# Attention scores computed for a pair of heads in one three-bank PSUM tile, with a new query split layout and PSUM banks moved between pools

A Trainium2 kernel in Tile, reviewed for correctness before it was run.

## The reference

~~~python
import jax, jax.numpy as jnp
from jax import lax
import numpy as np
D_MODEL = 1024
BATCH = 1
SEQ = 2048
DEPTH = 2
CHUNK = 64
MIX_WIDTH = D_MODEL
ATT_HEADS = 8
ATT_HEAD_DIM = 64
ATT_WIDTH = ATT_HEADS * ATT_HEAD_DIM
LEFT_CHUNKS = 8
BAND = (LEFT_CHUNKS + 1) * CHUNK
REL_CLIP = 256
RET_HEADS = 4
RET_HEAD_DIM = 128
RET_WIDTH = RET_HEADS * RET_HEAD_DIM
SPLIT_WIDTHS = (ATT_WIDTH, ATT_WIDTH, ATT_WIDTH, ATT_WIDTH,
                RET_WIDTH, RET_WIDTH, RET_WIDTH, RET_WIDTH)
IN_WIDTH = sum(SPLIT_WIDTHS)
EPS = 1e-6
ROPE_BASE = 10000.0
NEG_INF = -1e30
kernel_name = "hybrid_chunked_attn_retention"
def rms_norm(x, gain=None):
    xf = x.astype(jnp.float32)
    y = xf * lax.rsqrt(jnp.mean(xf * xf, axis=-1, keepdims=True) + EPS)
    if gain is not None:
        y = y * gain.astype(jnp.float32)
    return y.astype(x.dtype)
def rotary_tables(positions, dim):
    inv_freq = 1.0 / (ROPE_BASE ** jnp.linspace(0.0, 1.0, dim // 2, dtype=jnp.float32))
    ang = positions.astype(jnp.float32)[:, None] * inv_freq[None, :]
    return jnp.cos(ang), jnp.sin(ang)
def apply_rotary(t, cos, sin):
    t1, t2 = jnp.split(t, 2, axis=-1)
    c = cos[None, :, None, :]
    s = sin[None, :, None, :]
    return jnp.concatenate([t1 * c - t2 * s, t1 * s + t2 * c], axis=-1)
def chunked_rel_attention(q, k, v, rel_bias):
    b, s, h, dh = q.shape
    nc = s // CHUNK
    qc = q.astype(jnp.float32).reshape(b, nc, CHUNK, h, dh)
    pad = ((0, 0), (LEFT_CHUNKS * CHUNK, 0), (0, 0), (0, 0))
    kp = jnp.pad(k.astype(jnp.float32), pad).reshape(b, nc + LEFT_CHUNKS, CHUNK, h, dh)
    vp = jnp.pad(v.astype(jnp.float32), pad).reshape(b, nc + LEFT_CHUNKS, CHUNK, h, dh)
    kb = jnp.concatenate([kp[:, j:j + nc] for j in range(LEFT_CHUNKS + 1)], axis=2)
    vb = jnp.concatenate([vp[:, j:j + nc] for j in range(LEFT_CHUNKS + 1)], axis=2)
    scores = jnp.einsum("bnqhd,bnkhd->bnhqk", qc, kb) * (dh ** -0.5)
    q_off = jnp.arange(CHUNK)[:, None] + LEFT_CHUNKS * CHUNK
    k_off = jnp.arange(BAND)[None, :]
    dist = q_off - k_off
    bias = rel_bias.astype(jnp.float32)[:, jnp.clip(dist, -REL_CLIP, REL_CLIP) + REL_CLIP]
    key_pos = (jnp.arange(nc)[:, None] - LEFT_CHUNKS) * CHUNK + k_off
    valid = (key_pos >= 0)[None, :, None, None, :]
    scores = jnp.where(valid, scores + bias[None, None], NEG_INF)
    p = jax.nn.softmax(scores, axis=-1)
    out = jnp.einsum("bnhqk,bnkhd->bnqhd", p, vb)
    return out.reshape(b, s, h * dh)
def chunkwise_retention(q, k, v, cos, sin):
    b, s, h, dk = q.shape
    dv = v.shape[-1]
    nc = s // CHUNK
    q = apply_rotary(q.astype(jnp.float32), cos, sin)
    k = apply_rotary(k.astype(jnp.float32), cos, sin) * (dk ** -0.5)
    v = v.astype(jnp.float32)
    log_g = jnp.log1p(-jnp.exp2(-5.0 - jnp.arange(h, dtype=jnp.float32)))
    idx = jnp.arange(CHUNK, dtype=jnp.float32)
    intra_decay = jnp.exp(jnp.abs(idx[:, None] - idx[None, :])[None] * log_g[:, None, None])
    k_decay = jnp.exp((CHUNK - 1 - idx)[None, :] * log_g[:, None])
    q_decay = jnp.exp((idx + 1.0)[None, :] * log_g[:, None])
    chunk_decay = jnp.exp(CHUNK * log_g)
    qc = q.reshape(b, nc, CHUNK, h, dk)
    kc = k.reshape(b, nc, CHUNK, h, dk)
    vc = v.reshape(b, nc, CHUNK, h, dv)
    att = jnp.einsum("bnihd,bnjhd->bnhij", qc, kc) * intra_decay[None, None]
    o_intra = jnp.einsum("bnhij,bnjhe->bnihe", att, vc)
    kv = jnp.einsum("bnjhd,hj,bnjhe->bnhde", kc, k_decay, vc)
    def step(state, kv_n):
        return state * chunk_decay[None, :, None, None] + kv_n, state
    _, states = lax.scan(step, jnp.zeros((b, h, dk, dv), jnp.float32), jnp.moveaxis(kv, 1, 0))
    states = jnp.moveaxis(states, 0, 1)
    o_inter = jnp.einsum("bnihd,hi,bnhde->bnihe", qc, q_decay, states)
    o = rms_norm(o_intra + o_inter)
    return o.reshape(b, s, h * dv)
def hybrid_layer(x, norm_gain, w_in, w_out, rel_bias, cos, sin):
    b, s, _ = x.shape
    hn = rms_norm(x, norm_gain)
    proj = hn @ w_in.astype(hn.dtype)
    cuts = list(np.cumsum(SPLIT_WIDTHS)[:-1])
    aq, ak, av, ag, rq, rk, rv, rg = jnp.split(proj, cuts, axis=-1)
    ya = chunked_rel_attention(aq.reshape(b, s, ATT_HEADS, ATT_HEAD_DIM),
                               ak.reshape(b, s, ATT_HEADS, ATT_HEAD_DIM),
                               av.reshape(b, s, ATT_HEADS, ATT_HEAD_DIM), rel_bias)
    yr = chunkwise_retention(rq.reshape(b, s, RET_HEADS, RET_HEAD_DIM),
                             rk.reshape(b, s, RET_HEADS, RET_HEAD_DIM),
                             rv.reshape(b, s, RET_HEADS, RET_HEAD_DIM), cos, sin)
    y = jnp.concatenate([ya * jax.nn.silu(ag.astype(jnp.float32)),
                         yr * jax.nn.silu(rg.astype(jnp.float32))], axis=-1).astype(x.dtype)
    return x + y @ w_out.astype(x.dtype)
def setup_inputs(seed: int = 0) -> dict:
    key = jax.random.key(seed)
    kx, kg, ki, ko, kb, kf = jax.random.split(key, 6)
    x = jax.random.normal(kx, (BATCH, SEQ, D_MODEL), jnp.float32)
    positions = jnp.arange(SEQ, dtype=jnp.int32)
    norm_gain = 1.0 + 0.02 * jax.random.normal(kg, (DEPTH, D_MODEL), jnp.float32)
    w_in = jax.random.normal(ki, (DEPTH, D_MODEL, IN_WIDTH), jnp.float32) * D_MODEL ** -0.5
    w_out = jax.random.normal(ko, (DEPTH, MIX_WIDTH, D_MODEL), jnp.float32) * MIX_WIDTH ** -0.5
    rel_bias = 0.1 * jax.random.normal(kb, (DEPTH, ATT_HEADS, 2 * REL_CLIP + 1), jnp.float32)
    final_gain = 1.0 + 0.02 * jax.random.normal(kf, (D_MODEL,), jnp.float32)
    return {"x": x, "positions": positions, "norm_gain": norm_gain, "w_in": w_in,
            "w_out": w_out, "rel_bias": rel_bias, "final_gain": final_gain}
def reference(x, positions, norm_gain, w_in, w_out, rel_bias, final_gain):
    cos, sin = rotary_tables(positions, RET_HEAD_DIM)
    for layer in range(DEPTH):
        x = hybrid_layer(x, norm_gain[layer], w_in[layer], w_out[layer], rel_bias[layer], cos, sin)
    return rms_norm(x, final_gain)
_drawn_inputs = setup_inputs
def setup_inputs(seed=0):
    import zlib
    import numpy as np
    out = dict(_drawn_inputs(seed))
    spreads = {}
    factors = {'rel_bias': 8.0, 'final_gain': 2.703}
    for name, (base, spread) in spreads.items():
        noise = np.random.default_rng([zlib.crc32(name.encode()), seed]).standard_normal(out[name].shape)
        drawn = base * np.exp(spread * noise) if base else spread * noise
        out[name] = __import__('jax').numpy.asarray(drawn.astype(out[name].dtype))
    for name, factor in factors.items():
        out[name] = (out[name] * factor).astype(out[name].dtype)
    return out
~~~

## The kernel before

This version passed the check below.

Parts that the change does not touch are left out, as marked.

~~~python
from contextlib import ExitStack
import concourse.bass as bass
import concourse.tile as tile
from concourse import mybir
from concourse.masks import make_identity
from concourse._compat import with_exitstack
F16 = mybir.dt.float16
BF16 = mybir.dt.bfloat16
F32 = mybir.dt.float32
I32 = mybir.dt.int32
AF = mybir.ActivationFunctionType
ALU = mybir.AluOpType
AX = mybir.AxisListType
PSUM = bass.MemoryType.PSUM
DRAM = bass.MemoryType.DRAM
P = 128
EPS = 1e-6
HALF_PI = 1.5707963267948966
RELW = 767
NEG = -1e20
LN_PSC = 10 * 0.6931471805599453
@with_exitstack
def hybrid_trunk(ctx: ExitStack, tc: tile.TileContext, x, pos, gain, gcol, w_in, w_out, rel, fgain,
                 invf, dmask, dcol, out):
    nc = tc.nc
    SEQ, D = x.shape
    DEPTH = w_in.shape[0]
    KT = D // P
    NT = SEQ // P
    NS = SEQ // 512
    NSW = 4
    act, dve, pool, pe, sp = nc.scalar, nc.vector, nc.gpsimd, nc.tensor, nc.sync
    E = mybir.EngineType
    ctx.enter_context(tc.manual_schedule(engines={E.PE, E.Activation, E.DVE, E.Pool}))
    cp = ctx.enter_context(tc.tile_pool(name="cp", bufs=1))
    b1 = ctx.enter_context(tc.tile_pool(name="b1", bufs=1))
    b2 = ctx.enter_context(tc.tile_pool(name="b2", bufs=2))
    b3 = ctx.enter_context(tc.tile_pool(name="b3", bufs=3))
    hp = ctx.enter_context(tc.tile_pool(name="hp", bufs=NS))
    w4 = ctx.enter_context(tc.tile_pool(name="w4", bufs=3))
    gp = ctx.enter_context(tc.tile_pool(name="gp", bufs=5))
    dp = ctx.enter_context(tc.tile_pool(name="dp", bufs=1, space=DRAM))
    psD = ctx.enter_context(tc.tile_pool(name="psD", bufs=2, space=PSUM))
    psS = ctx.enter_context(tc.tile_pool(name="psS", bufs=1, space=PSUM))
    psR = ctx.enter_context(tc.tile_pool(name="psR", bufs=4, space=PSUM))
    quarter = cp.tile([P, 1], F32, tag="warm", name="quarter")
    pool.memset(quarter, HALF_PI)
    rdc = cp.tile([P, 4], F32, tag="rdc", name="rdc")
    act.activation(rdc[:, 0:1], quarter, AF.Sin)
    ones = cp.tile([P, 1], BF16, tag="ones", name="ones")
    pool.memset(ones, 1.0)
    ident = cp.tile([P, P], F32, tag="ident", name="ident")
    make_identity(nc, ident)
    mhalf = cp.tile([P, 1], F32, tag="mhalf", name="mhalf")
    pool.memset(mhalf, -0.5)
    invf_sb = cp.tile([P, 1], F32, tag="invf", name="invf_sb")
    gsb = cp.tile([P, DEPTH * KT], F32, tag="gsb", name="gsb")
    dcs = cp.tile([P, 12], F32, tag="dcs", name="dcs")
    y_d = [dp.tile([P, D], F32, tag=f"y_d{t}", name=f"y_d{t}") for t in range(NT)]
    x_d = [dp.tile([P, D], F32, tag=f"x_d{t}", name=f"x_d{t}") for t in range(NT)]
    tab_d = [dp.tile([2, P, 512], F32, tag=f"tab{n}", name=f"tab{n}") for n in range(NS)]
    TWO_PI = 6.283185307179586
    P1 = TWO_PI * 4096.0
    PA, PB, PC, PD = 25600.0, 134.0, 1.921875, 84.0 / 16384.0
    PE_ = P1 - PA - PB - PC - PD
    QA = 6.28125
    QB = round((TWO_PI - QA) * 2.0 ** 21) / 2.0 ** 21
    QC = TWO_PI - QA - QB
    MAGIC = 12582912.0
    PI_CL = 3.14159250259399414
    def tables(ns, wk):
# ... lines 72 to 80 left out
        def rnd(dst, src, mul):
            dve.tensor_scalar(dst, src, mul, MAGIC, op0=ALU.mult, op1=ALU.add)
            dve.tensor_scalar(dst, dst, -MAGIC, None, op0=ALU.add)
        act.activation(ang, pi, AF.Copy, scale=invf_sb[:, 0:1])
        yield
        rnd(k, ang, 1.0 / P1)
# ... lines 87 to 94 left out
        for kk, c in ((k2, QA), (k, PD), (k2, QB), (k, PE_), (k2, QC)):
            mulsub(ang, kk, c)
            yield
        dve.tensor_scalar(ang, ang, PI_CL, -PI_CL, op0=ALU.min, op1=ALU.max)
        yield
        dve.scalar_tensor_tensor(out=k, in0=ang, scalar=-1.0, in1=ang, op0=ALU.mult, op1=ALU.max)
        yield
        act.activation(r, ang, AF.Sin)
        act.activation(k2, k, AF.Sin, scale=-1.0, bias=quarter[:, 0:1])
        yield
        act.activation(ang, r, AF.Copy, scale=-1.0)
        yield
        def store(i, n, hf):
            sl = slice(hf * 64, hf * 64 + 64)
            cs = slice(hf * 256, hf * 256 + 256)
            ws = slice(i * 256, i * 256 + 256)
            sp.dma_start(tab_d[n][0, 0:64, cs], k2[sl, ws])
            sp.dma_start(tab_d[n][0, 64:128, cs], k2[sl, ws])
            sp.dma_start(tab_d[n][1, 0:64, cs], ang[sl, ws])
            sp.dma_start(tab_d[n][1, 64:128, cs], r[sl, ws])
            if hf == 1:
                tab_done.add(n)
# ... lines 117 to 121 left out
    TAB_STEPS = 18
    class St:
        pass
    def norm_scale(sq, nm, ig=None, k=14):
        e = b2.tile([P, 1], I32, tag="p2e", name=f"e{nm}")
        s = b2.tile([P, 1], I32, tag="p2s", name=f"s{nm}", bufs=8)
        i = b2.tile([P, 1], I32, tag="p2i", name=f"i{nm}", bufs=12)
        dve.tensor_scalar(e, sq.bitcast(I32), 24, 23, op0=ALU.logical_shift_right, op1=ALU.logical_shift_left)
        dve.tensor_scalar(s, e, -1.0, float((190 + k) << 23), op0=ALU.mult, op1=ALU.add)
        dve.tensor_scalar(i, e, float((64 - k) << 23), None, op0=ALU.add)
        if ig is not None:
            dve.tensor_tensor(i.bitcast(F32), i.bitcast(F32), ig, op=ALU.mult)
        return s.bitcast(F32), i.bitcast(F32)
    gains = {}
    def gain_load(l):
        g = gains.setdefault(l, St())
        g.b = cp.tile([P, D], F32, tag="gb", name=f"gb{l}")
        sp.dma_start(g.b, gain[l:l + 1, :].to_broadcast([P, D]))
    def gain_scale(l):
        g = gains.setdefault(l, St())
        small = lambda tag, w=1, t=F32: b2.tile([P, w], t, tag=tag, name=f"{tag}{l}", bufs=1)
        m, gk = small("gsq", KT), small("gsk", KT)
        ss, i2, e2 = small("gss"), small("gs2", 1, I32), small("gs3", 1, I32)
        raw = gsb[:, l * KT:(l + 1) * KT]
        dve.tensor_tensor_reduce(out=m, in0=raw, in1=raw, scale=1.0, scalar=0.0, op0=ALU.mult, op1=ALU.add, accum_out=ss)
        mb = lowp(ss, f"g{l}")
        yield
        s_, i_ = norm_scale(allsum(mb, f"g{l}", 2.0 ** -60), f"g{l}", None, -1)
        g.i = b2.tile([P, 1], F32, tag="gi", name=f"gi{l}")
# ... lines 151 to 153 left out
        dve.tensor_tensor(gk, gk, gk, op=ALU.mult)
        dve.tensor_tensor_reduce(out=m, in0=gk, in1=gk, scale=1.0, scalar=0.0, op0=ALU.mult, op1=ALU.add, accum_out=ss)
        mb = lowp(ss, f"h{l}")
        yield
# ... lines 158 to 162 left out
        g.m = b2.tile([P, 1], F32, tag="gm", name=f"gm{l}")
        g.e = b2.tile([P, 1], F32, tag="ge", name=f"ge{l}")
        g.s = b2.tile([P, 1], I32, tag="gv", name=f"gv{l}", bufs=1)
# ... lines 166 to 171 left out
    def mul_cols(tag, a, b, c, nm, bufs=3):
        t_ = b2.tile([P, 1], F32, tag=tag, name=f"{tag}{nm}", bufs=bufs)
        act.activation(t_, a, AF.Copy, scale=c)
        if b is not None:
            act.activation(t_, t_, AF.Copy, scale=b[:, 0:1])
        return t_
    hT = {}
    ring = {}
    def squares(xt, nm, junk):
        ss = b2.tile([P, 1], F32, tag="ss", name=f"ss{nm}", bufs=4)
        act.activation(junk, xt, AF.Square, accum_out=ss)
        return ss
    def rms_of(ss, m, e, nm):
        dve.tensor_scalar(ss, ss, m, e, op0=ALU.mult, op1=ALU.add)
        rs = b2.tile([P, 1], F32, tag="rs", name=f"rs{nm}", bufs=4)
        pool.tensor_tensor(rs, ss, mhalf, op=ALU.pow)
        return rs
    def hT_of(l, n):
        if (l, n) not in hT:
            hT[l, n] = (hp.tile([P, KT, 512], F16, tag="hTh", name=f"hTh{l}_{n}"),
                        hp.tile([P, KT, 512], F16, tag="hTl", name=f"hTl{l}_{n}"))
        return hT[l, n]
    def row_pair(nm):
        return (b2.tile([P, 1280], F16, tag="sc", name=f"rh{nm}")[:, 0:D],
                b2.tile([P, 1280], F16, tag="pq", name=f"rl{nm}")[:, 0:D])
    def rows_hi(rows, xt, s_=None):
        act.activation(rows[0], xt, AF.Copy, scale=1.0 if s_ is None else s_[:, 0:1])
    def rows_lo(rows, xt, s_=None):
        if s_ is None:
# ... lines 201 to 206 left out
    class Tok:
# ... lines 208 to 210 left out
        def sq(self):
            self.ss = b2.tile([P, 1], F32, tag="ss", name=f"ss{self.nm}", bufs=4)
# ... lines 213 to 219 left out
        def tr(self):
            self.pt = []
            for h in range(2):
                pt = psR.tile([P, KT // 2, P], F32, tag="small", name=f"pt{self.nm}_{h}")
                for kt in range(KT // 2):
                    c = (h * KT // 2 + kt) * P
                    pe.transpose(pt[:, kt, :], self.x[:, c:c + P], ident)
                self.pt.append(pt)
        def hi(self):
            if self.rows:
                self.rw = (self.rows[:, 0:D], self.rows[:, D:2 * D])
                act.activation(self.rw[0], self.x, AF.Copy)
                return
            for h in range(2):
                act.activation(self.hh[:, h * KT // 2:(h + 1) * KT // 2, :], self.pt[h], AF.Copy,
                               scale=gains[0].s[:, 0:1])
        def lo(self):
            if self.rows:
                dve.tensor_tensor(self.rw[1], self.x, self.rw[0], op=ALU.subtract)
                return
            for h in range(2):
                ks = slice(h * KT // 2, (h + 1) * KT // 2)
                dve.scalar_tensor_tensor(out=self.hl[:, ks, :], in0=self.pt[h], scalar=gains[0].s[:, 0:1],
                                         in1=self.hh[:, ks, :], op0=ALU.mult, op1=ALU.subtract)
        def dma(self):
            transpose_rows(self.rw, self.hh, self.hl)
    TSEC = (0, 1, 4, 5)
    VSEC = (2, 6, 3, 7)
    def load_sec(src, nm, halves=False):
        v = src.rearrange("(k p) c -> p k c", p=P)
        if not halves:
            st = w4.tile([P, KT, P], F32, tag="w4", name=f"st{nm}")
# ... lines 252 to 254 left out
        st = [b2.tile([P, 3 - i, 512], F16, tag=("rot2", "rot3")[i], name=f"st{nm}_{i}") for i in range(2)]
# ... lines 256 to 260 left out
    def sumsq(sts, nm, dst):
        m1 = b2.tile([P, len(sts)], F32, tag="m1", name=f"m1{nm}", bufs=4)
# ... lines 263 to 267 left out
    def lowp(m1, nm):
        mb = b2.tile([P, 1], BF16, tag="mb", name=f"mb{nm}", bufs=4)
        dve.tensor_copy(mb, m1)
        return mb
    def allsum(mb, nm, lo=2.0 ** -60, ps=None):
        if ps is None:
            ps = psR.tile([P, 512], F32, tag="small", name=f"ms{nm}")
        pe.matmul(ps[:, 0:1], ones.to_broadcast([P, P]), mb, start=True, stop=True)
        m2 = b2.tile([P, 1], F32, tag="m2", name=f"m2{nm}")
# ... lines 277 to 289 left out
    def T_units(g, iv, nm, j):
        if j == 1:
            g.c = mul_cols("c", iv[0], iv[1], 2.0 ** 9, nm)
            g.nc = mul_cols("nc", g.c, None, -1.0, nm)
            g.ci = b2.tile([P, 1], F32, tag="ci", name=f"ci{nm}", bufs=3)
# ... lines 295 to 298 left out
    class Sections:
        def __init__(self, l, s, g, halves=False):
            g.msk = b2.tile([P, P], F32, tag="msk", name=f"msk{l}_{s}")
# ... lines 302 to 306 left out
            g.h = b3.tile([P, 4, KT, P], F16, tag="wh", name=f"wh{self.nm}")
            g.l = b3.tile([P, 4, KT, P], F16, tag="wl", name=f"wl{self.nm}")
# ... lines 309 to 311 left out
        def square(self, j):
            nm = f"{self.nm}{j}"
            self.sq[j] = lowp(sumsq(self.sts[j], nm, self.g.h[:, j]), nm)
        def scale(self, j):
            nm = f"{self.nm}{j}"
            self.sv[j], self.iv[j] = norm_scale(allsum(self.sq[j], nm), nm, gains[self.l].i)
        def split(self, j):
# ... lines 319 to 321 left out
            T_units(g, iv, nm, j)
    def prep_T(l, s, g, halves=False, w=None):
        w = w or Sections(l, s, g, halves)
        if (l, s) == (0, 1):
# ... lines 326 to 353 left out
    def V_units(l, s, g, iv, nm):
# ... lines 355 to 364 left out
        dve.tensor_scalar(g.re, g.re, EPS, 2.0 ** -120, op0=ALU.mult, op1=ALU.max)
        dve.tensor_scalar(g.re, g.re, 2.0 ** 120, None, op0=ALU.min)
        g.ra = mul_cols("ra", gk, dcs[:, 8 + s:9 + s], 1.0, nm)
        yield
    def prep_V(l, s, g):
        nm = f"V{l}_{s}"
        g.vh = b3.tile([P, KT, 512], F16, tag="wh", name=f"wh{nm}")
        g.vl = b3.tile([P, KT, 512], F16, tag="wl", name=f"wl{nm}")
# ... lines 373 to 377 left out
        def sq(j):
            return sumsq(sts[j], f"{nm}{j}", g.vh[:, :, j * P:(j + 1) * P])
        def cv(j, s_):
            return convert(sts[j], g.vh[:, :, j * P:(j + 1) * P], g.vl[:, :, j * P:(j + 1) * P], s_)
        def rest(k):
            for _ in range(k):
# ... lines 384 to 413 left out
    def prep_V_next(l, g):
        nm = f"V{l}_0"
        src = [w_in[l, :, VSEC[j] * 512:VSEC[j] * 512 + P] for j in range(4)]
        sts = [load_sec(src[j], f"{nm}{j}", True) for j in range(2)]
        yield
        for j in (2, 3):
            st = b2.tile([P, KT, P], F32, tag="q", name=f"st{nm}{j}")
# ... lines 421 to 423 left out
        g.vh = b3.tile([P, KT, 512], F16, tag="wh", name=f"wh{nm}")
        g.vl = b3.tile([P, KT, 512], F16, tag="wl", name=f"wl{nm}")
# ... lines 426 to 440 left out
    def prep_Omax(l, go):
        nm = f"O{l}"
        mm = b2.tile([P, 1], F32, tag="omax", name=f"omax{nm}")
# ... lines 444 to 463 left out
        go.os = b2.tile([P, 1], F32, tag="o_s", name=f"o_s{l}")
        go.oi = b2.tile([P, 1], F32, tag="o_i", name=f"o_i{l}")
# ... lines 466 to 468 left out
    def prep_O(l, c, g, go):
        nm = f"O{l}_{c}"
        g.vh = b3.tile([P, KT, 512], F16, tag="wh", name=f"wh{nm}")
        g.vl = b3.tile([P, KT, 512], F16, tag="wl", name=f"wl{nm}")
# ... lines 473 to 480 left out
    NH = 4 * 2 * DEPTH
    rel_d = dp.tile([NH, RELW + 1], F32, tag="rel_d", name="rel_d")
    def rel_reverse():
        c8 = (RELW + 1) // P
        rl = b2.tile([P, D], F32, tag="q", name="rl")
        rt = b1.tile([P, c8, NH], F32, tag="dT", name="rt")
        anti = b1.tile([P, KT, P], F16, tag="ktok", name="anti").rearrange("p k c -> p (k c)").bitcast(F32)[:, 0:P]
# ... lines 488 to 493 left out
        ps = psR.tile([P, c8, NH], F32, tag="small", name="rlt")
        for c in range(c8):
            pe.transpose(ps[:, c, :], rl[0:NH, c * P:(c + 1) * P], ident[0:NH, 0:NH])
        dve.tensor_copy(rt, ps)
        yield
        for hf in range(2):
            pr = psR.tile([P, c8 // 2, P], F32, tag="small", name=f"rlr{hf}")
            for c in range(c8 // 2):
                pe.matmul(pr[0:NH, c, :], rt[:, c8 - 1 - hf * c8 // 2 - c, :], anti, start=True, stop=True)
            dve.tensor_copy(rl[0:NH, hf * P * c8 // 2:(hf + 1) * P * c8 // 2],
                            pr[0:NH].rearrange("p c i -> p (c i)"))
        sp.dma_start(rel_d, rl[0:NH, 0:RELW + 1])
        yield
    def bias_scratch(l, s):
        for hh in range(2):
            h = 2 * s + hh
            d = dp.tile([P * RELW], F32, tag=f"toep{h % 4}", name=f"toep{l}_{h}")
# ... lines 511 to 516 left out
    def bias_tiles(l, s, g):
        g.bias = []
        for hh in range(2):
            h = 2 * s + hh
            bt = b3.tile([P, 640], F32, tag="bias", name=f"bias{l}_{h}")
            i = sp.dma_start(bt, toep[l, h][127:127 + P * (RELW - 1)].rearrange("(p w) -> p w", w=RELW - 1)[:, 0:640])
            if hh == 0:
                in_turn(i)
            yield
            pool.memset(bt[64:128, 0:64], NEG)
            pool.memset(bt[0:64, 576:640], NEG)
            act.activation(bt, bt, AF.Copy, scale=g.ci[:, 0:1])
            g.bias.append(bt)
            yield
    pipe = []
    def in_turn(i):
        if not ring.get("free"):
            return
        tc.keep_in_program_order(i)
    def flow(k=0):
# ... lines 537 to 550 left out
    def in_order(apart, terms):
        return [(kt, w) for w in terms for kt in range(KT)] if apart else [(kt, w) for kt in range(KT) for w in terms]
    def dense_T(l, s, n, g, st):
        hh, hl = hT[l, n]
        nm = f"{l}_{s}_{n}"
        st.tabc = b1.tile([P, 512], F32, tag="tabc", name=f"tabc{nm}")
        st.tabs = b1.tile([P, 512], F32, tag="tabs", name=f"tabs{nm}")
        def tab_load():
            while n not in tab_done:
                pull(1)
            in_turn(sp.dma_start(st.tabc, tab_d[n][0]))
            in_turn(sp.dma_start(st.tabs, tab_d[n][1]))
        first = (l, s, n) == (0, 0, 0)
        def soon(fn):
            if first:
                fn()
            else:
                later(1, fn)
        def evacuate(j, ps):
            if j == 0:
                st.q = b2.tile([P, 2, 2, 512], F16, tag="q", name=f"q{nm}")
                qq = b1.tile([P, 2, 512], F16, tag="qq", name=f"qq{nm}")
                act.activation(qq[:, 0, :], ps, AF.Copy, scale=2.0 ** -16)
                def q_rest():
                    dve.scalar_tensor_tensor(out=qq[:, 1, :], in0=ps, scalar=2.0 ** -16, in1=qq[:, 0, :], op0=ALU.mult,
                                             op1=ALU.subtract)
                    soon(q_copies)
                def q_copies():
                    for hx in range(2):
                        for half in range(2):
                            in_turn(sp.dma_start(st.q[half * 64:half * 64 + 64, hx], qq[hx * 64:hx * 64 + 64]))
                soon(q_rest)
            elif j == 1:
                st.k = b3.tile([P, 2, 512], F16, tag="k", name=f"k{nm}")
                kk = b1.tile([P, 2, 512], F16, tag="swp", name=f"kk{nm}")
                kh, kl = kk[:, 0, :], kk[:, 1, :]
                act.activation(kh, ps, AF.Copy, scale=2.0 ** -16)
                def k_rest():
                    dve.scalar_tensor_tensor(out=kl, in0=ps, scalar=2.0 ** -16, in1=kh, op0=ALU.mult, op1=ALU.subtract)
                    sp.dma_start(st.k[0:64, 0, :], kh[0:64, :])
# ... lines 591 to 594 left out
            else:
                w = 5 - j
                rot = b2.tile([P, w, 512], F16, tag=f"rot{j}", name=f"rot{nm}_{j}")
                if j == 2:
                    raw = rot[:, 1:3].rearrange("p a c -> p (a c)").bitcast(F32)
                else:
                    raw = b1.tile([P, 512], F32, tag="qq", name=f"raw{nm}")
                act.activation(raw, ps, AF.Copy, scale=2.0 ** -16)
                def swap(rot=rot, raw=raw, j=j):
                    swp = b1.tile([P, 512], F32, tag="swp", name=f"swp{nm}_{j}")
# ... lines 605 to 610 left out
                    def upper():
                        act.activation(rot[:, 0], raw, AF.Copy)
                    def lower():
                        dve.tensor_tensor(rot[:, 1], raw, rot[:, 0], op=ALU.subtract)
                    def third():
                        act.activation(rot[:, 2], rot[:, 0], AF.Copy, scale=2.0 ** -11)
                    def tokens():
                        st.kt = b1.tile([P, KT, P], F16, tag="ktok", name=f"kt{nm}")
                        sp.dma_start_transpose(out=st.kt, in_=rot.rearrange("p a c -> p (a c)"))
                    if not first:
                        plan = {3: turn, 6: upper, 7: lower, **({9: third} if j == 2 else {10: tokens})}
                    elif j == 2:
                        plan = {4: turn, 11: upper, 12: lower, 13: third}
                    else:
                        plan = {3: turn, 5: upper, 6: lower, 7: tokens}
                    for k_, fn in plan.items():
                        later(k_, fn)
                if j == 2:
                    st.rq = rot
# ... lines 630 to 635 left out
        if first:
            ps = [psD.tile([P, 512], F32, tag="dense", name=f"dT{nm}_{j}") for j in range(2)]
            for (j, a) in ((0, 0), (0, 1), (0, 2), (1, 0), (1, 1), (1, 2), (0, 3), (1, 3)):
                cs = slice(a * P, (a + 1) * P)
                m = 0
                for (w_, h_) in ((g.h, hh), (g.h, hl), (g.l, hh)):
                    for kt in range(KT):
                        pe.matmul(ps[j][:, cs], w_[:, j, kt, :], h_[:, kt, cs], start=(m == 0), stop=(m == 23))
                        m += 1
                yield
# ... lines 646 to 648 left out
        for j in range(2 if first else 0, 4):
            if j == 2 and not first:
                tab_load()
            if first:
                ps = psR.tile([P, 512], F32, tag="small", name=f"dT{nm}_{j}")
            else:
                ps = psD.tile([P, 512], F32, tag="dense", name=f"dT{nm}_{j}")
# ... lines 656 to 658 left out
            for kt, (w_, h_) in in_order(j == 0, ((g.h, hh), (g.l, hh), (g.h, hl))):
                pe.matmul(ps, w_[:, j, kt, :], h_[:, kt, :], start=(m == 0), stop=(m == 23))
                m += 1
                if m in (8, 16) or (m == 24 and first):
                    yield
            evacuate(j, ps)
            yield
    def dense_V(l, s, n, g, st):
        hh, hl = hT[l, n]
        nm = f"{l}_{s}_{n}"
        st.v = b3.tile([P, 4, 2, 129], F16, tag="v", name=f"v{nm}")
# ... lines 670 to 673 left out
        for a in range(4):
            ps = psD.tile([P, 512], F32, tag="dense", name=f"dV{nm}_{a}")
            m = 0
            for kt, (w_, h_) in in_order(a == 0, ((g.vh, hh), (g.vh, hl), (g.vl, hh))):
                pe.matmul(ps, h_[:, kt, a * P:(a + 1) * P], w_[:, kt, :], start=(m == 0), stop=(m == 23))
                m += 1
                if m in (8, 16):
                    yield
            rv = gp.tile([P, 3, P], F16, tag="rv", name=f"rv{nm}_{a}")
            gt = gp.tile([P, 256], F32, tag="gt", name=f"gt{nm}_{a}")
            pv_ = ps[:, 0:P].rearrange("p (h d) -> p h d", h=2)
            vh_ = st.v[:, a, :, 0:64]
            act.activation(vh_, pv_, AF.Copy, scale=2.0 ** -16)
            act.activation(gt, ps[:, 256:512], AF.Tanh, scale=g.ugh[:, 0:1])
            act.activation(rv[:, 0], ps[:, P:256], AF.Copy, scale=g.urv[:, 0:1])
            act.activation(rv[:, 2], rv[:, 0], AF.Copy, scale=2.0 ** -11)
            def rests(a=a, ps=ps, pv_=pv_, vh_=vh_, rv=rv, gt=gt):
                dve.scalar_tensor_tensor(out=st.v[:, a, :, 65:129], in0=pv_, scalar=2.0 ** -16, in1=vh_,
# ... lines 692 to 696 left out
            st.rv.append(rv)
            st.g.append(gt)
            yield
    def attention(l, s, n, g, st, prev):
        units = []
        for a in range(4):
            for hx in range(2):
                units.append((a, hx))
        ya = {}
        def qk(a, hx):
            u = St()
            u.a, u.hx = a, hx
            u.nm = f"{l}_{s}_{n}_{a}_{hx}"
            u.nb = nb = min(5, 4 * n + a + 1)
            u.w = w = nb * P
            u.kts = [(st if t // 4 == n else prev, t % 4) for t in range(4 * n + a + 1 - nb, 4 * n + a + 1)]
            S = psS.tile([P, 1024], F32, tag="S", name=f"S{u.nm}")
            cs = slice(a * P, (a + 1) * P)
            cuts = sorted({0, nb} | {j for j in range(nb) if u.kts[j] == (st, 0) or j == 4})
            for j0, j1 in zip(cuts, cuts[1:]):
                q_, a_ = u.kts[j0]
                k_ = q_.k[:, hx, a_ * P:(a_ + j1 - j0) * P]
                o = S[:, j0 * P:j1 * P]
                pe.matmul(o, st.q[:, hx, 0, cs], k_, start=True, stop=False)
                pe.matmul(o, st.q[:, hx, 1, cs], k_, start=False, stop=True)
            v = b2.tile([P, 640], F32, tag="sc", name=f"sc{u.nm}")[:, 0:w]
            m = b2.tile([P, 1], F32, tag="mq", name=f"mq{u.nm}")
            dve.tensor_tensor_reduce(out=v, in0=S[:, 0:w], in1=g.bias[hx][:, 640 - w:640], scale=1.0, scalar=-3.0e38,
                                     op0=ALU.add, op1=ALU.max, accum_out=m)
            dve.tensor_scalar(m, m, g.nc[:, 0:1], LN_PSC, op0=ALU.mult, op1=ALU.add)
            act.activation(v, v, AF.Exp, bias=m[:, 0:1], scale=g.c[:, 0:1])
            pq = b2.tile([P, 1280], F16, tag="pq", name=f"pq{u.nm}")
            act.activation(pq[:, 0:w], v, AF.Copy)
            pool.tensor_tensor(pq[:, w:2 * w], v, pq[:, 0:w], op=ALU.subtract)
            u.p = b2.tile([P, 10, P], F16, tag="pT", name=f"pT{u.nm}")[:, 0:2 * nb, :]
            later(1, lambda: sp.dma_start_transpose(out=u.p, in_=pq[:, 0:2 * w]))
            return u
        def pv(u):
            t = 4 * n + u.a
            o = psR.tile([P, 512], F32, tag="small", name=f"o{u.nm}")
            for b, (q_, a_) in enumerate(u.kts):
                v_ = q_.v[:, a_, u.hx, :]
                pe.matmul(o[:, 0:65], u.p[:, b, :], v_[:, 0:65], start=(b == 0), stop=False)
                pe.matmul(o[:, 0:64], u.p[:, b, :], v_[:, 65:129], start=False, stop=False)
                pe.matmul(o[:, 0:65], u.p[:, u.nb + b, :], v_[:, 0:65], start=False, stop=(b == u.nb - 1))
            def out_():
                rl = b2.tile([P, 1], F32, tag="rl", name=f"rl{u.nm}")
                dve.reciprocal(rl, o[:, 64:65])
                dve.tensor_tensor(rl, rl, g.ka, op=ALU.mult)
                if u.hx == 0:
                    ya[u.a] = b2.tile([P, P], F32, tag="ya", name=f"ya{u.nm}")
                y = ya[u.a]
                vs = slice(u.hx * 64, u.hx * 64 + 64)
                dve.scalar_tensor_tensor(out=y[:, vs], in0=o[:, 0:64], scalar=rl[:, 0:1], in1=st.g[u.a][:, vs],
                                         op0=ALU.mult, op1=ALU.mult)
                if u.hx == 1:
                    later(1, lambda: in_turn(sp.dma_start(y_d[t][:, s * P:(s + 1) * P], y)))
            later(1, out_)
        ret = retention(l, s, n, g, st)
        rounds_ret = (5, 10, 10, 14, 14, 18, 18, 23) if (l, s, n) == (0, 0, 0) else [6 * a + b for a in range(4) for b in (0, 5)]
        for i, (a, hx) in enumerate(units):
            flow(1)
            u = qk(a, hx)
            for r in range(3 * i, 3 * i + 3):
                for _ in range(rounds_ret.count(r)):
# ... lines 762 to 765 left out
    def products(out_, pairs):
        for i, (w_, m_) in enumerate(pairs):
            pe.matmul(out_, w_, m_, start=(i == 0), stop=(i + 1 == len(pairs)))
    def upper_of(dst, src):
        act.activation(dst[:, 0], src, AF.Copy, scale=2.0 ** -11)
    def rest_of(dst, src):
        dve.scalar_tensor_tensor(out=dst[:, 1], in0=dst[:, 0], scalar=-2.0 ** 11, in1=src, op0=ALU.mult, op1=ALU.add)
    def retention(l, s, n, g, st):
        for a in range(4):
            t = 4 * n + a
            nm = f"{l}_{s}_{t}"
            cs = slice(a * P, (a + 1) * P)
            last = t == NT - 1
            r1 = psR.tile([P, 512], F32, tag="small", name=f"r1{nm}")
            products(r1[:, 0:P], [(st.rk[:, i, cs], st.rq[:, j, cs]) for i, j in ((0, 0), (0, 1), (1, 0))])
            dT = b1.tile([P, 2, P], F16, tag="dT", name=f"dT{nm}")
            later(1, lambda r1=r1: dve.tensor_tensor(r1[:, P:2 * P], r1[:, 0:P], g.msk, op=ALU.mult))
# ... lines 783 to 785 left out
            r2 = psR.tile([P, 512], F32, tag="small", name=f"r2{nm}")
            rv = st.rv[a]
            terms = [(dT[:, 0], rv[:, 0]), (dT[:, 0], rv[:, 1])]
            if t > 0:
                sh = ring["halves"]
                terms += [(st.rq[:, 0, cs], sh[:, 0]), (st.rq[:, 1, cs], sh[:, 0]), (st.rq[:, 2, cs], sh[:, 1])]
            products(r2[:, 0:P], terms + [(dT[:, 1], rv[:, 2])])
            if not last:
                kh, kl = st.kt[:, a, :], st.kt[:, 4 + a, :]
                products(r2[:, P:2 * P], [(kh, rv[:, 0]), (kh, rv[:, 1]), (kl, rv[:, 0])])
                if t == 0:
                    ring["state"] = b1.tile([P, P], F32, tag="state", name=f"state{nm}")
                ns = ring["state"]
                sh = ring["halves"] = b1.tile([P, 2, P], F16, tag="sh", name=f"sh{nm}")
# ... lines 800 to 807 left out
                later(3, lambda sh=sh, ns=ns: rest_of(sh, ns))
                later(5, lambda ns=ns: act.activation(ns, ns, AF.Copy, scale=(1.0 - 2.0 ** (-5 - s)) ** P))
            ss = b2.tile([P, 1], F32, tag="rss", name=f"rss{nm}")
            def root(ss=ss):
                dve.tensor_scalar(ss, ss, g.ra[:, 0:1], g.re[:, 0:1], op0=ALU.mult, op1=ALU.add)
                pool.tensor_tensor(ss, ss, mhalf, op=ALU.pow)
            def fin(t=t, a=a, r2=r2, ss=ss, nm=nm):
                y = b1.tile([P, P], F32, tag="yr", name=f"yr{nm}")
                dve.scalar_tensor_tensor(out=y, in0=r2[:, 0:P], scalar=ss[:, 0:1], in1=st.g[a][:, P:256],
                                         op0=ALU.mult, op1=ALU.mult)
                later(1, lambda: in_turn(sp.dma_start(y_d[t][:, 512 + s * P:512 + (s + 1) * P], y)))
            later(2, lambda r2=r2, ss=ss: act.activation(r2[:, 2 * P:3 * P], r2[:, 0:P], AF.Square,
                                                         accum_out=ss))
# ... lines 821 to 823 left out
    def y_load(l, t):
# ... lines 825 to 827 left out
        if t < 8:
            u.y = w4.tile([P, D], F32, tag="w4", name=f"yy{u.nm}")
        else:
            u.y = b2.tile([P, D], F32, tag="q", name=f"yy{u.nm}")
        i = sp.dma_start(u.y, y_d[t])
        if t > 1:
            in_turn(i)
        return u
    def x_load(l, u):
        if l + 1 == DEPTH or u.t < 12:
            f = (hT[l, 0] if l + 1 == DEPTH else hT_of(l + 1, NS - 1))[u.t // 2 % 2].rearrange("p k c -> p (k c)").bitcast(F32)
            u.x = f[:, u.t % 2 * D:(u.t % 2 + 1) * D]
        else:
            u.x = w4.tile([P, D], F32, tag="w4", name=f"xx{u.nm}")
        i = sp.dma_start(u.x, x[u.t * P:(u.t + 1) * P, :] if l == 0 else x_d[u.t])
        if u.t:
            in_turn(i)
    def y_squares(l, u):
        u.m = b2.tile([P, 1], F32, tag="ym", name=f"ym{u.nm}")
        if l + 1 == DEPTH or u.t < 8:
            f = (hT[l, 1] if l + 1 == DEPTH else hT_of(l + 1, NS - 2))[u.t // 2 % 2].rearrange("p k c -> p (k c)")
            u.rows = [f[:, (u.t % 2 * 2 + i) * D:(u.t % 2 * 2 + i + 1) * D] for i in range(2)]
# ... lines 850 to 852 left out
    def y_scale(u, go):
        dve.tensor_scalar(u.m, u.m, 2.0 ** -100, None, op0=ALU.max)
        u.sy, iy = norm_scale(u.m, u.nm)
        u.sc = b2.tile([P, 1], F32, tag="osc", name=f"osc{u.nm}", bufs=4)
        dve.tensor_tensor(u.sc, iy, go.oi, op=ALU.mult)
    def y_turn(u):
        if u.t + 1 == NT:
            u.h, u.lo = (b2.tile([P, 10, P], F16, tag="pT", name=f"y{c}{u.nm}")[:, 0:KT, :] for c in "hl")
        else:
            u.h = b1.tile([P, KT, P], F16, tag=("tabc", "qq")[u.t % 2], name=f"yh{u.nm}")
            u.lo = b1.tile([P, KT, P], F16, tag=("tabs", "swp")[u.t % 2], name=f"yl{u.nm}")
        transpose_rows(u.rows, u.h, u.lo)
    def final(t, xt, at):
        def sq():
            return squares(xt, f"f{t}", psS.tile([P, D], F32, tag="S", name=f"fj{t}"))
# ... lines 868 to 874 left out
    def residual(l, t, xt, at, rows, on_pe):
# ... lines 876 to 882 left out
        def mul():
            u.x = xt if on_pe or rows else psS.tile([P, D], F32, tag="S", name=f"xn{nm}")
            dve.scalar_tensor_tensor(out=u.x, in0=xt, scalar=u.rs[:, 0:1], in1=gains[l].b, op0=ALU.mult, op1=ALU.mult)
        def turn():
            u.p = psS.tile([P, KT, P], F32, tag="S", name=f"pt{nm}")
            for kt in range(KT):
                pe.transpose(u.p[:, kt, :], xt[:, kt * P:(kt + 1) * P], ident)
        def upper():
            if on_pe:
                act.activation(hh, u.p, AF.Copy)
            else:
                u.rows = rows or row_pair(nm)
                rows_hi(u.rows, u.x)
        def lower():
# ... lines 897 to 912 left out
    def final_half(t, xt, c):
        lo, hi = xt[:, 0:512], xt[:, 512:1024]
        junk = psS.tile([P, D], F32, tag="S", name=f"fj{t}_{c}")
        ss = b2.tile([P, 1], F32, tag="ss", name=f"ssf{t}_{c}", bufs=4)
        part = (lo, hi[:, 0:256], hi[:, 256:512])[c]
        act.activation(junk[:, 0:(256 if c else 512)], part, AF.Square, accum_out=ss)
        if c == 0:
            dve.tensor_scalar(ss, ss, 1.0 / D, EPS, op0=ALU.mult, op1=ALU.add)
            ring["fss"] = ss
            pool.tensor_tensor(lo, lo, ring["fg"][:, 0:512], op=ALU.mult)
            return
        dve.scalar_tensor_tensor(out=ss, in0=ss, scalar=1.0 / D, in1=ring["fss"], op0=ALU.mult, op1=ALU.add)
        if c == 1:
            ring["fss"] = ss
            return
        rs = b2.tile([P, 1], F32, tag="rs", name=f"rsf{t}", bufs=4)
        pool.tensor_tensor(rs, ss, mhalf, op=ALU.pow)
# ... lines 930 to 951 left out
    def wout(l, go, gc, us, wT=None):
# ... lines 953 to 957 left out
        for r in range(6 * NT):
# ... lines 959 to 984 left out
            if r // 3 == 2 * NT - 1 and end:
                for m in range(16 * (i % 3), 16 * (i % 3) + 16):
# ... lines 987 to 990 left out
                    if m % 24 == 0:
                        ps = psD.tile([P, 512], F32, tag="dense", name=f"dO{l}_{t}_{c}_{q}")
# ... lines 993 to 1000 left out
            if i % 3 == 0:
                ps = psD.tile([P, 512], F32, tag="dense", name=f"dO{l}_{t}_{c}")
# ... lines 1003 to 1057 left out
    def norms_from_input(ts, spaces, rows, tab):
        def load(k):
            u = us[k]
            u.x = spaces[k] if spaces else w4.tile([P, D], F32, tag="w4", name=f"xin{u.t}")
# ... lines 1062 to 1098 left out
    xa = b3.tile([P, 2, D], F32, tag="wh", name="xa")
    xb = b3.tile([P, 2, D], F32, tag="wl", name="xb")
# ... lines 1101 to 1111 left out
    class Scales:
        used = 0
        def __init__(self, nm, w):
            self.nm, self.w = nm, w
            self.m = b2.tile([P, 2], F32, tag="qm", name=f"m1{nm}", bufs=5)[:, 0:w]
        def sq(self, k, src, dst):
            act.activation(dst, src, AF.Square, accum_out=self.m[:, k:k + 1])
        def lp(self):
            self.mb = b2.tile([P, 2], BF16, tag="qb", name=f"mb{self.nm}")[:, 0:self.w]
            dve.tensor_copy(self.mb, self.m)
        def sc(self):
# ... lines 1123 to 1126 left out
            if w == 2 and nm == "V2":
                ps_, w = b2.tile([P, 1], F32, tag="m2", name=f"m2s{nm}"), 1
                dve.tensor_reduce(ps_, ps, axis=AX.X, op=ALU.add)
                ps = ps_
            m2, e, s_, i_ = (b2.tile([P, 2], (F32, I32, I32, I32)[i], tag=f"q{i}", name=f"sc{i}{nm}",
# ... lines 1132 to 1144 left out
    W = Sections(0, 0, g00, False)
# ... lines 1146 to 1150 left out
    t0 = tables((0,), [gp.tile([P, 256], F32, tag="gt", name=f"wk{i}") for i in range(4)])
# ... lines 1152 to 1168 left out
    ms0 = psS.tile([P, D], F32, tag="S", name="ms0")
# ... lines 1170 to 1172 left out
    g00.vh = b3.tile([P, KT, 512], F16, tag="wh", name="whV0_0")
    g00.vl = b3.tile([P, KT, 512], F16, tag="wl", name="wlV0_0")
# ... lines 1175 to 1231 left out
    for l in range(DEPTH):
        gO = [Grp(), Grp()]
        go = Grp()
        for s in range(NSW):
            g = grp(l, s)
            for n in range(NS):
# ... lines 1238 to 1249 left out
                if (l, s) == (0, 0) and 0 < n < NS - 1:
                    if n == 1:
                        push(t1, TAB_STEPS - 7)
                    pairs = [xs0[0], w4.tile([P, D], F32, tag="w4", name="rows8") if n == 1 else xs0[1]]
# ... lines 1254 to 1290 left out
        if l + 1 == DEPTH:
            ring["fg"] = b3.tile([P, D], F32, tag="wh", name="fg")
# ... lines 1293 to 1346 left out
def kernel(**inputs):
# ... lines 1348 to 1354 left out
    for name, a in arrays_of(inputs).items():
        arrays[f"in_{name}_dram"] = a
        args.append(nc.dram_tensor(f"in_{name}_dram", a.shape, _mybir.dt.from_np(a.dtype), kind="ExternalInput").ap())
    shape = arrays["in_x_dram"].shape
    args.append(nc.dram_tensor("out_0_dram", shape, _mybir.dt.from_np(_np.dtype("float32")), kind="ExternalOutput").ap())
# ... lines 1360 to 1364 left out
~~~

## The change

The change computes the scores of both heads of a 128-query block together in one PSUM tile. The high half of q still multiplies the stacked high and low halves of k with all 128 rows. The low half of q is kept once, on its head's own 64 partitions, so the two heads' correction matmuls use different row halves of the array and can overlap. The column bases 0 and 896 keep each such pair in different banks, and psR gives up one bank to make room.

~~~diff
--- before.py
+++ after.py
@@ -41,9 +41,9 @@
     gp = ctx.enter_context(tc.tile_pool(name="gp", bufs=5))
     dp = ctx.enter_context(tc.tile_pool(name="dp", bufs=1, space=DRAM))
     psD = ctx.enter_context(tc.tile_pool(name="psD", bufs=2, space=PSUM))
     psS = ctx.enter_context(tc.tile_pool(name="psS", bufs=1, space=PSUM))
-    psR = ctx.enter_context(tc.tile_pool(name="psR", bufs=4, space=PSUM))
+    psR = ctx.enter_context(tc.tile_pool(name="psR", bufs=3, space=PSUM))
     quarter = cp.tile([P, 1], F32, tag="warm", name="quarter")
     pool.memset(quarter, HALF_PI)
     rdc = cp.tile([P, 4], F32, tag="rdc", name="rdc")
     act.activation(rdc[:, 0:1], quarter, AF.Sin)
@@ -567,19 +567,19 @@
             else:
                 later(1, fn)
         def evacuate(j, ps):
             if j == 0:
-                st.q = b2.tile([P, 2, 2, 512], F16, tag="q", name=f"q{nm}")
-                qq = b1.tile([P, 2, 512], F16, tag="qq", name=f"qq{nm}")
-                act.activation(qq[:, 0, :], ps, AF.Copy, scale=2.0 ** -16)
+                st.q = b2.tile([P, 3, 512], F16, tag="q", name=f"q{nm}")
+                qq = b1.tile([P, 512], F16, tag="qq", name=f"qq{nm}")
+                act.activation(qq, ps, AF.Copy, scale=2.0 ** -16)
                 def q_rest():
-                    dve.scalar_tensor_tensor(out=qq[:, 1, :], in0=ps, scalar=2.0 ** -16, in1=qq[:, 0, :], op0=ALU.mult,
+                    dve.scalar_tensor_tensor(out=st.q[:, 2, :], in0=ps, scalar=2.0 ** -16, in1=qq, op0=ALU.mult,
                                              op1=ALU.subtract)
                     soon(q_copies)
                 def q_copies():
                     for hx in range(2):
                         for half in range(2):
-                            in_turn(sp.dma_start(st.q[half * 64:half * 64 + 64, hx], qq[hx * 64:hx * 64 + 64]))
+                            in_turn(sp.dma_start(st.q[half * 64:half * 64 + 64, hx, :], qq[hx * 64:hx * 64 + 64, :]))
                 soon(q_rest)
             elif j == 1:
                 st.k = b3.tile([P, 2, 512], F16, tag="k", name=f"k{nm}")
                 kk = b1.tile([P, 2, 512], F16, tag="swp", name=f"kk{nm}")
@@ -702,27 +702,49 @@
         for a in range(4):
             for hx in range(2):
                 units.append((a, hx))
         ya = {}
+        spair = {}
+        def scores(a):
+            nb = min(5, 4 * n + a + 1)
+            kts = [(st if t // 4 == n else prev, t % 4) for t in range(4 * n + a + 1 - nb, 4 * n + a + 1)]
+            S = psS.tile([P, 1536], F32, tag="S", name=f"S{l}_{s}_{n}_{a}")
+            spair[a] = S
+            cs = slice(a * P, (a + 1) * P)
+            base = (0, 512 if nb < 5 else 896)
+            joins = {0, nb} | {j for j in range(nb) if kts[j] == (st, 0)}
+            edges = [{c for c in range(512, 1536, 512) if base[hx] < c < base[hx] + nb * P} for hx in range(2)]
+            edges = [{(c - base[hx]) // P for c in edges[hx]} for hx in range(2)]
+            def part(hx, j0, j1):
+                q_, a_ = kts[j0]
+                return S[:, base[hx] + j0 * P:base[hx] + j1 * P], q_.k[:, :, a_ * P:(a_ + j1 - j0) * P]
+            opened = set()
+            for hx in range(2):
+                cuts = sorted(joins | edges[hx])
+                for j0, j1 in zip(cuts, cuts[1:]):
+                    o, k_ = part(hx, j0, j1)
+                    bank = (base[hx] + j0 * P) // 512
+                    pe.matmul(o, st.q[:, hx, cs], k_[:, hx, :], start=bank not in opened, stop=False)
+                    opened.add(bank)
+            cuts = sorted(joins | edges[0] | edges[1])
+            for j0, j1 in zip(cuts, cuts[1:]):
+                for hx in range(2):
+                    o, k_ = part(hx, j0, j1)
+                    rows = slice(hx * 64, hx * 64 + 64)
+                    pe.matmul(o, st.q[rows, 2, cs], k_[rows, hx, :], start=False, stop=True)
         def qk(a, hx):
             u = St()
             u.a, u.hx = a, hx
             u.nm = f"{l}_{s}_{n}_{a}_{hx}"
             u.nb = nb = min(5, 4 * n + a + 1)
             u.w = w = nb * P
             u.kts = [(st if t // 4 == n else prev, t % 4) for t in range(4 * n + a + 1 - nb, 4 * n + a + 1)]
-            S = psS.tile([P, 1024], F32, tag="S", name=f"S{u.nm}")
-            cs = slice(a * P, (a + 1) * P)
-            cuts = sorted({0, nb} | {j for j in range(nb) if u.kts[j] == (st, 0) or j == 4})
-            for j0, j1 in zip(cuts, cuts[1:]):
-                q_, a_ = u.kts[j0]
-                k_ = q_.k[:, hx, a_ * P:(a_ + j1 - j0) * P]
-                o = S[:, j0 * P:j1 * P]
-                pe.matmul(o, st.q[:, hx, 0, cs], k_, start=True, stop=False)
-                pe.matmul(o, st.q[:, hx, 1, cs], k_, start=False, stop=True)
+            if hx == 0:
+                scores(a)
+            S = spair[a][:, 0:w] if hx == 0 else spair[a][:, 896:1536] if nb == 5 else spair[a][:, 512:512 + w]
             v = b2.tile([P, 640], F32, tag="sc", name=f"sc{u.nm}")[:, 0:w]
             m = b2.tile([P, 1], F32, tag="mq", name=f"mq{u.nm}")
-            dve.tensor_tensor_reduce(out=v, in0=S[:, 0:w], in1=g.bias[hx][:, 640 - w:640], scale=1.0, scalar=-3.0e38,
+            dve.tensor_tensor_reduce(out=v, in0=S, in1=g.bias[hx][:, 640 - w:640], scale=1.0, scalar=-3.0e38,
                                      op0=ALU.add, op1=ALU.max, accum_out=m)
             dve.tensor_scalar(m, m, g.nc[:, 0:1], LN_PSC, op0=ALU.mult, op1=ALU.add)
             act.activation(v, v, AF.Exp, bias=m[:, 0:1], scale=g.c[:, 0:1])
             pq = b2.tile([P, 1280], F16, tag="pq", name=f"pq{u.nm}")
~~~

## The check

The check is the build for the chip, then a run in the instruction-level simulator with its race detector on. The run must end, and the outputs must be finite and agree with the reference within bounds. The ways it can end:

A. it passes
B. a data race: two accesses to the same memory (SBUF, PSUM or DRAM) that nothing orders, a PSUM bank conflict among them
C. a semaphore race: a wait that different increments can meet, or an increment or clear that is not ordered with a wait and can change what the wait sees
D. deadlock or hang: instructions wait on each other for ever, whether the build finds the cycle, the simulator stops, or the run times out
E. NaN or inf turns up in an output or on the way
F. wrong values: finite, but they differ from the reference by more than the check allows
G. a read of memory that was never written or still holds another tile's data, or an access out of bounds
H. the build refuses the kernel: no space, an operand or instruction that the hardware rules do not allow, or a check of the builder such as low-precision accumulation
I. the chip stops the program with an error

## The review, before the run

**PSUM space.** `[P, 1536]` F32 is 6 KiB, or three banks. psD 2 + psS 3 + psR 3 = 8, so it fits. The other "S" tiles (`ms0`, `fj`, `xn`, `pt`) are smaller and share the slot.

**Columns and banks.**
- With nb < 5 (n = 0 only), head 0 stays in 0..511 and head 1 in 512..1023. There are no edges and one start per bank.
- With nb = 5, head 0 covers 0..639 and head 1 covers 896..1535. The edges are {4} and {1}.
- The join is at j = 4 - a, so no k slice runs past its 512 columns.
- The read slices `[:, 0:w]`, `[:, 896:1536]` and `[:, 512:512 + w]` match these bases.

**Written bits.** `start=bank not in opened` gives one start each to banks 0, 1 and 2.
- Head 0's j = 4 opens bank 1. Head 1's j = 0 at 896..1023 then writes with start=False onto cleared bits and overwrites.
- Under the Trainium skill's PSUM page, a start clears the bits of the whole bank in the quadrants written, so nothing stale is added.
- No start hits a bank after its first matmul, and the second pass covers every column once.

**Row tiles.** The same page forbids two row tiles in one bank at the same time. For nb = 5 and a = 0 or 3, the second pass goes (bank 0, low rows), (1, high), (0, low), (2, high), (1, low), (2, high). Neighbours always differ in bank. The two visits to bank 1, from different row halves, have only a 384-column matmul on each row half between them, and no wait or drain. For a = 1 and a = 2 the extra cut only splits the bank 0 / bank 2 pair.

**q buffers.** `st.q[:, 2, :]` is written by DVE, and slots 0 and 1 by four DMAs. These regions are disjoint and Tile orders both before PE. The "q" slot is now taken by DVE in `q_rest` instead of by a DMA. Two bufs serve the current block and the next one, and the block before that is finished in code order. `qq` shrinks consistently with its DMAs.

**k layout.** The low pass reads `k_[rows, hx, :]`, so head 1 needs its high k on partitions 64..127. The visible line `st.k[0:64, 0, :], kh[0:64, :]` proves head 0 only. The old code worked with either order, because both q halves were duplicated. A reversed head 1 would lose the ql·kh term, about 2^-12 relative. The hand-written copies fit the partition-preserving layout, but no visible line closes this.

**Numerics.** Only ql·kl is dropped, about 2^-22 relative. The dense products already drop the same kind of term.

**S lifetime.** S now lives from `qk(a, 0)` to the reduce of `qk(a, 1)`. The next `scores` comes after that reduce in code, so attention alone cannot cycle. A `residual` step falling between the two units would block DVE on its own later reduce. That needs the output projection to run inside attention, and the visible code does not show it.

**psR at three slots: least trust.** PE, ACT, DVE and Pool run in code order.
- `r1` lives about three flows: the DVE mask product at `later(1)`, then its split.
- `r2` lives about four flows, to `fin`.
- `o` lives one flow, to `out_`.
- In the regular pattern `r2` is written at round 6a+5 and the next `r1` at 6a+6, so `r1`, `r2` and `o` can all be live and exactly fill three slots.
- A background `allsum` at that moment would need a fourth. Its DVE read stands before the DVE reads that would free a slot, so that would be a cycle found at build.
- If background steps are pulled only by `flow(1)` at unit starts (rounds 3i), `r1` and `r2` do not normally overlap there: at 6a+6 only `r2` is live, and by 6a+9 `r1` is finished.
- The first block, with rounds (5,10,10,14,14,...), is tighter at flows 12 and 15.
- `Tok.tr` takes two tiles per token. A wait there ends through ACT and DVE work that does not need PE.

The column and bit arithmetic closes. Among what stays open are the psR count, the k layout and the two visits to bank 1.

Chances: A 47%, B 5%, C 1%, D 29%, E 1%, F 10%, G 2%, H 4%, I 1%.
Forecast: A

## The result

The version deadlocked.

~~~text
DeadlockException: Deadlock detected!
Tile msk0_2_4039 (needed by I-4040, InstDMACopy from kernel.py::302) is waiting for a slot of tag 'msk' of pool 'b2' (bufs=2); all of that tag's slots are held by msk0_0_156, msk0_1_2449.
Tile hTh1_3_11287 (needed by I-11289, InstDMACopy from kernel.py::864) is waiting for a slot of tag 'hTh' of pool 'hp' (bufs=4); all of that tag's slots are held by hTh0_0_146, hTh0_1_148, hTh0_2_152, hTh0_3_150.
Tile stV0_11_2932 (needed by I-2933, InstDMACopy from kernel.py::252) is waiting for a slot of tag 'w4' of pool 'w4' (bufs=3); all of that tag's slots are held by stT0_12_2478, stT0_13_2676, stV0_10_2930.
Tile msT0_12_2855 (needed by I-2856, InstMatmult from kernel.py::275) is waiting for a slot of tag 'small' of pool 'psR' (bufs=3); all of that tag's slots are held by o0_0_2_1_0_2810, r10_0_10_2850, r20_0_9_2782.
If the tiles on a line above must be live at the same time, raise bufs= for their tag or give some of them another tag.
  line 1382, in kernel: with _tile.TileContext(nc) as tc:
~~~

## The repair

A later version passed the same check. Against the failing version:

~~~diff
--- before.py
+++ after.py
@@ -36,19 +36,19 @@
     b1 = ctx.enter_context(tc.tile_pool(name="b1", bufs=1))
     b2 = ctx.enter_context(tc.tile_pool(name="b2", bufs=2))
     b3 = ctx.enter_context(tc.tile_pool(name="b3", bufs=3))
     hp = ctx.enter_context(tc.tile_pool(name="hp", bufs=NS))
     w4 = ctx.enter_context(tc.tile_pool(name="w4", bufs=3))
     gp = ctx.enter_context(tc.tile_pool(name="gp", bufs=5))
     dp = ctx.enter_context(tc.tile_pool(name="dp", bufs=1, space=DRAM))
     psD = ctx.enter_context(tc.tile_pool(name="psD", bufs=2, space=PSUM))
     psS = ctx.enter_context(tc.tile_pool(name="psS", bufs=1, space=PSUM))
-    psR = ctx.enter_context(tc.tile_pool(name="psR", bufs=3, space=PSUM))
+    psR = ctx.enter_context(tc.tile_pool(name="psR", bufs=4, space=PSUM))
     quarter = cp.tile([P, 1], F32, tag="warm", name="quarter")
     pool.memset(quarter, HALF_PI)
     rdc = cp.tile([P, 4], F32, tag="rdc", name="rdc")
     act.activation(rdc[:, 0:1], quarter, AF.Sin)
     ones = cp.tile([P, 1], BF16, tag="ones", name="ones")
     pool.memset(ones, 1.0)
     ident = cp.tile([P, P], F32, tag="ident", name="ident")
     make_identity(nc, ident)
     mhalf = cp.tile([P, 1], F32, tag="mhalf", name="mhalf")
@@ -697,59 +697,43 @@
             st.rv.append(rv)
             st.g.append(gt)
             yield
     def attention(l, s, n, g, st, prev):
         units = []
         for a in range(4):
             for hx in range(2):
                 units.append((a, hx))
         ya = {}
-        spair = {}
-        def scores(a):
-            nb = min(5, 4 * n + a + 1)
-            kts = [(st if t // 4 == n else prev, t % 4) for t in range(4 * n + a + 1 - nb, 4 * n + a + 1)]
-            S = psS.tile([P, 1536], F32, tag="S", name=f"S{l}_{s}_{n}_{a}")
-            spair[a] = S
-            cs = slice(a * P, (a + 1) * P)
-            base = (0, 512 if nb < 5 else 896)
-            joins = {0, nb} | {j for j in range(nb) if kts[j] == (st, 0)}
-            edges = [{c for c in range(512, 1536, 512) if base[hx] < c < base[hx] + nb * P} for hx in range(2)]
-            edges = [{(c - base[hx]) // P for c in edges[hx]} for hx in range(2)]
-            def part(hx, j0, j1):
-                q_, a_ = kts[j0]
-                return S[:, base[hx] + j0 * P:base[hx] + j1 * P], q_.k[:, :, a_ * P:(a_ + j1 - j0) * P]
-            opened = set()
-            for hx in range(2):
-                cuts = sorted(joins | edges[hx])
-                for j0, j1 in zip(cuts, cuts[1:]):
-                    o, k_ = part(hx, j0, j1)
-                    bank = (base[hx] + j0 * P) // 512
-                    pe.matmul(o, st.q[:, hx, cs], k_[:, hx, :], start=bank not in opened, stop=False)
-                    opened.add(bank)
-            cuts = sorted(joins | edges[0] | edges[1])
-            for j0, j1 in zip(cuts, cuts[1:]):
-                for hx in range(2):
-                    o, k_ = part(hx, j0, j1)
-                    rows = slice(hx * 64, hx * 64 + 64)
-                    pe.matmul(o, st.q[rows, 2, cs], k_[rows, hx, :], start=False, stop=True)
         def qk(a, hx):
             u = St()
             u.a, u.hx = a, hx
             u.nm = f"{l}_{s}_{n}_{a}_{hx}"
             u.nb = nb = min(5, 4 * n + a + 1)
             u.w = w = nb * P
             u.kts = [(st if t // 4 == n else prev, t % 4) for t in range(4 * n + a + 1 - nb, 4 * n + a + 1)]
-            if hx == 0:
-                scores(a)
-            S = spair[a][:, 0:w] if hx == 0 else spair[a][:, 896:1536] if nb == 5 else spair[a][:, 512:512 + w]
+            S = psS.tile([P, 1024], F32, tag="S", name=f"S{u.nm}")
+            cs = slice(a * P, (a + 1) * P)
+            cuts = sorted({0, nb} | {j for j in range(nb) if u.kts[j] == (st, 0) or j == 4})
+            rows = slice(hx * 64, hx * 64 + 64)
+            parts = []
+            for j0, j1 in zip(cuts, cuts[1:]):
+                q_, a_ = u.kts[j0]
+                parts.append((S[:, j0 * P:j1 * P], q_.k[:, hx, a_ * P:(a_ + j1 - j0) * P]))
+            opened = set()
+            for (j0, (o, k_)) in zip(cuts, parts):
+                pe.matmul(o, st.q[:, hx, cs], k_, start=j0 // 4 not in opened, stop=False)
+                opened.add(j0 // 4)
+            for i, (j0, (o, k_)) in enumerate(zip(cuts, parts)):
+                pe.matmul(o, st.q[rows, 2, cs], k_[rows], start=False,
+                          stop=i + 1 == len(parts) or cuts[i + 1] // 4 != j0 // 4)
             v = b2.tile([P, 640], F32, tag="sc", name=f"sc{u.nm}")[:, 0:w]
             m = b2.tile([P, 1], F32, tag="mq", name=f"mq{u.nm}")
-            dve.tensor_tensor_reduce(out=v, in0=S, in1=g.bias[hx][:, 640 - w:640], scale=1.0, scalar=-3.0e38,
+            dve.tensor_tensor_reduce(out=v, in0=S[:, 0:w], in1=g.bias[hx][:, 640 - w:640], scale=1.0, scalar=-3.0e38,
                                      op0=ALU.add, op1=ALU.max, accum_out=m)
             dve.tensor_scalar(m, m, g.nc[:, 0:1], LN_PSC, op0=ALU.mult, op1=ALU.add)
             act.activation(v, v, AF.Exp, bias=m[:, 0:1], scale=g.c[:, 0:1])
             pq = b2.tile([P, 1280], F16, tag="pq", name=f"pq{u.nm}")
             act.activation(pq[:, 0:w], v, AF.Copy)
             pool.tensor_tensor(pq[:, w:2 * w], v, pq[:, 0:w], op=ALU.subtract)
             u.p = b2.tile([P, 10, P], F16, tag="pT", name=f"pT{u.nm}")[:, 0:2 * nb, :]
             later(1, lambda: sp.dma_start_transpose(out=u.p, in_=pq[:, 0:2 * w]))
             return u
~~~

## Which parts matter

Each of these was run through the same check:

- only the part of the repair at lines 45 to 45 (from `psR = ctx.enter_context(tc.tile_pool(name="psR", bufs=3, space=PSUM))`) of the failing version: was refused by the build ("ValueError: Not enough space for pool "psR" with 8 kb per partition, max_allocated=0 in MemoryType.PSUM. There was 3 banks left /   Pool allocated at kernel.py:45 /   line 1383, in kernel: hybrid_trunk(tc, *args)")
- only the part of the repair at lines 741 to 746 (from `if hx == 0:`) of the failing version: deadlocked, as before
- the repair without its part at lines 45 to 45 (from `psR = ctx.enter_context(tc.tile_pool(name="psR", bufs=3, space=PSUM))`) of the failing version: deadlocked, as before
- the repair without its part at lines 706 to 733 (from `spair = {}`) of the failing version: passed the check

## Why

**The fault.** The change lowers the rotating PSUM pool at line 45 to `tc.tile_pool(name="psR", bufs=3, space=PSUM)`. The bank it frees goes to the three-bank `S = psS.tile([P, 1536], F32, tag="S", ...)`. Nothing in the change reduces what uses psR's tag "small": `r1`, `r2`, `o`, `Tok.tr` and the background `allsum` still draw on it.

**Decoding the message.**
- `o0_0_2_1_0` is layer 0, section 0, n=2, unit a=1, hx=0.
- `r20_0_9` is t=9, so a=1 of that block.
- `r10_0_10` is t=10, so a=2.
- `msT0_12` is the `allsum` tile for j=2 of section T0_1, that is, weight preparation for the next section.

In code order, by tile number, they stand as r2 (2782), o (2810), r1 (2850) and then ms (2855). The three holders come before the waiter. This agrees with the regular schedule 0, 5, 6, 11, 12, ..., if each step of `retention` issues one of `r1` and `r2`. Then `r2` of a=1 falls at round 11 and `r1` of a=2 at round 12.

**The cycle.**
- PE reaches the `allsum` matmul (I-2856) and needs a fourth slot.
- Only five numbers separate the `r1` tile from the ms tile, and the three `products` matmuls take some of them. The mask product on `r1` is deferred with `later(1, ...)`, and the split into `dT` follows it. So the accesses that release `r1` stand after `allsum` in the code.
- In `scale`, `norm_scale(allsum(...))` puts DVE work that depends on ms directly behind that matmul. DVE is kept in code order by `tc.manual_schedule`, so the mask product queues behind it.
- So ms waits for a slot, the slot waits for DVE work, and that work stands behind the reader of ms.

`o` is released by `out_`, deferred with `later(1, out_)`, and `r2` by `fin`, whose scheduling line is left out. That their remaining reads also stand after I-2856 is inferred from their being listed as held.

**The other lines of the message are consequences.** `stV0_11` (2932) is later in code than `stT0_12` (2478). `stT0_12` is the staging tile whose scale is the stuck ms result. `msk0_2` and `hTh1_3` are loads far ahead in code, waiting for slots that tiles of sections 0 and 1 and of layer 0 still hold.

**What the repair does.** Two parts work together.
- `psR` goes back to `bufs=4`, so ms has a slot while `r1`, `r2` and `o` are live.
- `qk` goes back to one `[P, 1024]` S per head, which takes two banks: 2 + 2 + 4 = 8.

The runs decide this:
- The line 45 part alone was refused for space, since 2 + 3 + 4 = 9 banks.
- The `qk` part alone deadlocked as before.
- The repair without the line 45 part deadlocked as before.
- The repair without deleting `scores` passed, because the function is then never called.

So the paired score tile is not the cycle itself. Its part in this failure is that it takes the bank that brings psR down to three. This is a cure: the cyclic wait no longer exists. The new q layout and the half-row correction matmuls stay in the passing version and have no part in the fault.

**Not settled.** The left-out lines do not show which call pulls the weight preparation between `r1` and its mask product. The paired banks and the shared start flags of `scores` never reached the simulator, so whether they are right is not run. No run pairs the heads with four psR slots, because that does not fit. The `in0=S[:, 0:w]` edit is isolated by no run.

## On a chip

The build stops at the cycle, so there is no program to run. The fault is still real and not a checker's complaint: the Trainium skill's PSUM page says VectorE's queue is strict FIFO, so this instruction order with three banks would leave TensorE and VectorE waiting on each other for ever. This rests on that page and on the code's fixed engine order; it was not run.

## The review in hindsight

The review named the cause and chose another letter. It gave psR least trust and counted that "`r1`, `r2` and `o` can all be live and exactly fill three slots". It also wrote that "A background `allsum` at that moment would need a fourth". That is the tool's fourth "Tile" line, tile for tile, and D still got only 29%.

The step that went wrong is "If background steps are pulled only by `flow(1)` at unit starts (rounds 3i), `r1` and `r2` do not normally overlap there: at 6a+6 only `r2` is live". No printed line shows that `flow(1)` is the only such place, and `tab_load` prints a `pull(1)` of its own, whose body is left out. The lines that would show every pull point are left out, so it could not be closed either way. The failure came just there: `r1` of t=10 fits round 12, the 6a+6 case, and ms came right after it.

The printed code did show that no user of tag "small" had been removed or shortened while a slot was taken. With three live tiles counted against three slots, a favourable unseen schedule was thin ground for A.

The bank sum was right, and so was finding psR the weakest place. The k layout doubt is closed as far as the check can tell: the repaired version reads `k_[rows]` in the same way and passes.

## What to carry to other kernels

When a change takes PSUM slots from a shared tag to enlarge another tile, list every user of the tag, background helpers included, and count the tiles live at the worst point. If the live tiles already equal the slots, a helper that draws one more, and whose own read stands on an in-order engine ahead of the reads that would free each of those slots, closes a cycle. Treat a schedule that avoids this as unproven until a line shows where the helper can run. Fitting the banks is a separate test from having enough slots: here four slots with the large tile did not fit, and three deadlocked.
